# A change to a kernel

A Trainium2 kernel in raw Bass. Each change is traced through the code before it is run; then its result is given, and at the end why.

## The inputs

From the reference program:

~~~python
D_MODEL = 1024
BATCH = 1
SEQ = 512
DEPTH = 2
CTX_LEN = 256
GRID_W = 64
MIX_W = D_MODEL
FOURIER_W = MIX_W // 4
FOURIER_GROUPS = 4
FOURIER_GD = FOURIER_W // FOURIER_GROUPS
POOL_W = MIX_W // 4
POOL_WINDOWS = (2, 4, 8, 16)
POOL_GD = POOL_W // len(POOL_WINDOWS)
ATTN_W = MIX_W - FOURIER_W - POOL_W
QK_DIM = 64
V_DIM = 2 * QK_DIM
N_HEADS = ATTN_W // V_DIM
QK_W = N_HEADS * 2 * QK_DIM
Q_BLOCK = 128
ROPE_THETA = 10000.0
EPS = 1e-6
A_OFF = 0
B_OFF = A_OFF + FOURIER_W
Q_OFF = B_OFF + POOL_W
K_OFF = Q_OFF + QK_W
V_OFF = K_OFF + QK_W
G_OFF = V_OFF + ATTN_W
IN_W = G_OFF + MIX_W
HEAD_DIM = 128
RET_HEADS = D_MODEL // (2 * HEAD_DIM)
RET_DK = HEAD_DIM
RET_DV = HEAD_DIM
HGRN_HEADS = D_MODEL // (2 * HEAD_DIM)
HGRN_DK = HEAD_DIM
HGRN_DV = HEAD_DIM
RET_WIDTH = RET_HEADS * RET_DV
HGRN_WIDTH = HGRN_HEADS * HGRN_DV
MIX_WIDTH = RET_WIDTH + HGRN_WIDTH
RET_QK_W = RET_HEADS * RET_DK
HGRN_QK_W = HGRN_HEADS * HGRN_DK
IN_COLS = sum(SPLIT_SIZES)
D_FF = 2816
def setup_inputs(seed=0):
    out = dict(first_inputs(seed))
    for name, value in second_inputs(seed + 1).items():
        if name != "x":
            out[name + "_2"] = value
    return out
def setup_inputs(seed=0):
    import zlib
    import numpy as np
    out = dict(_drawn_inputs(seed))
    spreads = {}
    factors = {'norm_g': 3.99,
     'qk_norm_g': 8.0,
     'lam_vecs': 4.487,
     'subln_g': 7.383,
     'ret_norm_w_2': 26.189,
     'hgrn_norm_w_2': 27.146,
     'hgrn_lb_logits_2': 8.0,
     'norm1_w_2': 6.784,
     'norm2_w_2': 7.677,
     'ada_b_2': 3.791,
     'conv_b_2': 47.022,
     'final_norm_w_2': 7.33}
    for name, (base, spread) in spreads.items():
        noise = np.random.default_rng([zlib.crc32(name.encode()), seed]).standard_normal(out[name].shape)
        drawn = base * np.exp(spread * noise) if base else spread * noise
        out[name] = jnp.asarray(drawn.astype(out[name].dtype))
    for name, factor in factors.items():
        out[name] = (out[name] * factor).astype(out[name].dtype)
    return out
~~~

## The kernel

This version passes the check below. Parts that the changes do not touch are left out, as marked.

~~~python
import math
from collections import namedtuple
import numpy as np
import concourse.bass as bass
from concourse import mybir
F32 = mybir.dt.float32
F32R = mybir.dt.float32r
BF16 = mybir.dt.bfloat16
I32 = mybir.dt.int32
ALU = mybir.AluOpType
ACT = mybir.ActivationFunctionType
AX = mybir.AxisListType.X
P = 128
D = 1024
KT = D // P
TX = 512
TC = 256
TA = TX + TC
EPS = 1e-6
GRID_W = 64
QK = 64
# ... lines 22 to 24 left out
LEVELS = (1, 2, 4, 8, 16, 32, 64)
SLOT = FFH * P
MOD_COLS = 512
# ... lines 28 to 30 left out
HALVES = (slice(0, QK), slice(QK, P))
# ... lines 32 to 35 left out
RQ, RK, RV, RG, HQ, HF, HI, HG = range(0, 32, 4)
# ... lines 37 to 57 left out
    for which, name in enumerate(("w_pool", "w_fourier")):
# ... lines 59 to 73 left out
    half = np.kron(np.eye(2), np.ones((QK, QK)))
# ... lines 75 to 122 left out
    for half in LEVELS:
# ... lines 124 to 162 left out
class Kernel:
    def __init__(self, nc, dram):
        self.nc, self.dram = nc, dram
        self.sem = Signals(*(nc.alloc_semaphore(name) for name in SIGNALS))
# ... lines 167 to 177 left out
    def place(self, name, shape, dt=F32, at=None):
# ... lines 179 to 200 left out
        self.ps = self.nc.alloc_psum_tensor("ps", [P, 8, 512], F32)
    def place_first(self):
        low = self.lower
# ... lines 204 to 218 left out
        self.proj_r = self.place("proj_rounded", [P, 18, TA], F32R, at=room)
# ... lines 220 to 227 left out
        self.a_q = [self.place(f"a_q{m}", [P, TA], F32R) for m in (0, 1)]
        self.a_khi = [self.place(f"a_khi{m}", [P, TA], F32R) for m in (0, 1)]
# ... lines 230 to 238 left out
        self.conditions = self.place("conditions", [P, 2, D])
        self.f_cw = self.place("f_cw", [P, 2, 2, P])
        self.mod_places = [self.place_mods("in", room + 16 * 3072, 1, self.conditions),
                           self.place_mods("out", low + 40960, 1, self.conditions)]
# ... lines 243 to 288 left out
    def modulation(self, l, first, n=1):
# ... lines 290 to 292 left out
    def column(self, name, k=0, n=1):
        return self.cols[:, self.col[name] + k:self.col[name] + k + n]
    def weight_tile(self, name, l, n, first=0, k=KT):
        return self.dram[name][l].rearrange("(k p) n -> p k n", p=P)[:, first:first + k, n * P:(n + 1) * P]
    def plan_tiles(self):
        self.tiles, self.stage_tiles, s = [], {}, self.sem
# ... lines 299 to 306 left out
        for l in (0, 1):
            bank = 1
            for n in (*range(TILE_Q), *heads, *range(TILE_G, TILE_G + KT)):
                parts = []
                for first, count in LENGTHS[0 if TILE_K <= n < TILE_G else l]:
                    bank = 1 - bank
# ... lines 313 to 317 left out
        for l in (0, 1):
            heads = [tile + r for r in range(HEADS) for tile in (RQ, RK, RV)]
            for i, n in enumerate((*range(HF, HI), *range(HQ, HF), *range(HI, HG), *heads, *range(RG, HQ), *range(HG, 32))):
# ... lines 321 to 323 left out
            for half in (0, 1):
                for i in range(FFH):
                    for j, name in enumerate(("w_gate_2", "w_val_2")):
                        add(("ffn", l, half), i, KT, 1, self.weight_tile(name, l, half * FFH + i), h2, only_x(j), "v")
# ... lines 328 to 332 left out
        for u, t in enumerate(self.tiles):
            done, read, free = [], [], []
            for p, (bank, _, _) in enumerate(t.parts):
                if p + 1 < len(t.parts):
                    halves += 1
                    done.append((s.x_used, halves))
                else:
                    done.append((s.weight_used, u + 1))
                counts[t.evac] += 1
                read.append((s.evacuated_a if t.evac == "a" else s.evacuated_v, counts[t.evac]))
                free.append(occupant.get(bank))
                occupant[bank] = read[-1]
            for table, entry in ((self.part_done, done), (self.part_read, read), (self.bank_free, free)):
                table.append(entry)
            self.evacuated.append(read[-1])
        self.buffers, self.landed, self.load_after, loads = [], [], [], [0, 0, 0]
        second = self.stage_tiles["in2", 0][0]
        for u, t in enumerate(self.tiles):
            v, depth = (u - second, 2) if t.ring else (u, 3)
# ... lines 352 to 355 left out
            self.landed.append((self.weight_landed[slot], loads[slot]))
            self.load_after.append(None if v < depth else (s.weight_split, u - 1) if t.ring else (s.weight_used, u - 2))
    def last_tile(self, stage):
        return self.stage_tiles[stage][-1]
    def plan_chunks(self):
        self.chunks, self.chunks_done = {}, {}
        done, turns, landed, last = 0, {}, [0, 0], {}
        def beside(stage, i, place, source, conditions, outs):
            nonlocal done
            turn = turns[place] = turns.get(place, -1) + 1
            buffer = turn % len(self.mod_places[place][1])
            landed[buffer] += 16
            self.chunks.setdefault((stage, i), []).append(Chunk(place, buffer, (self.mod_landed[buffer], landed[buffer]),
                                                                last.get(buffer, 0), done, source, conditions, outs))
            done += len(outs)
            last[buffer] = self.chunks_done[stage] = done
        def first(stage, i, l, n, rows):
            place = ("in", "out").index(stage[0])
            beside(stage, i, place, self.dram["w_mod_turned"][l, n * P:(n + 1) * P, :], 2,
                   [(v, self.mod1[:, l, v, n:n + 1], self.column("b_mod", 24 * l + n)) for v in rows])
        n = 0
# ... lines 377 to 404 stand in the diff
    k.vector_steps += 1
    k.nc.vector.wait_ge(k.sem.vector_step, k.vector_steps)
def load_tile(k, u):
    t, sync = k.tiles[u], k.nc.sync
    if k.load_after[u]:
        sync.wait_ge(*k.load_after[u])
    sync.dma_start(k.buffers[u][0].rearrange("p (k n) -> p k n", k=t.k), t.source).then_inc(k.landed[u][0], 16)
def round_tile(k, u):
    raw, hi, _ = k.buffers[u]
    k.nc.scalar.wait_ge(*k.landed[u])
    if u >= 2:
        k.nc.scalar.wait_ge(k.sem.weight_used, u - 1)
    k.nc.scalar.activation(hi, raw, ACT.Copy).then_inc(k.sem.weight_rounded, 1)
# ... lines 418 to 421 left out
def multiply_rows(k, u, p, rows, ready=None, after=None):
    t, tensor = k.tiles[u], k.nc.tensor
    _, hi, lo = k.buffers[u]
    bank, first, count = t.parts[p]
# ... lines 426 to 429 left out
    for q in rows:
        if ready:
            ready(q)
        cut = slice(q * P, (q + 1) * P)
        for n, (w, x) in enumerate(((hi, t.pair[0]), (hi, t.pair[1]), (lo, t.pair[0]))):
            last = tensor.matmul(k.ps[:, bank, 0:count], w[:, cut], x[q][:, first:first + count],
                                 start=(q == 0 and n == 0), stop=(q == t.k - 1 and n == 2))
        if q == t.k - 1:
            last.then_inc(k.part_done[u][p][0], 1)
        if after:
            after(q)
# ... lines 441 to 455 stand in the diff
        split_tile(k, u)
def linear_tensor(k, stage, ready=None):
    for i, u in enumerate(k.stage_tiles[stage]):
        multiply_tile(k, u, ready if i == 0 else None)
def linear_scalar(k, stage, then, evacuate=None, conditions=None):
    own = k.stage_tiles[stage]
# ... lines 462 to 482 stand in the diff
    vector.wait_ge(*c.landed)
    for n, (v, out, bias) in enumerate(c.outs):
        if c.done + n:
            vector.wait_ge(k.sem.mod_done, c.done + n)
        vector.tensor_tensor_reduce(out=products[:, :], in0=w[c.buffer][:, :], in1=conditions[:, v, :], scale=1.0,
# ... lines 488 to 493 stand in the diff
    for v in rows:
        row = k.mod_places[place][0][:, v, :]
        k.nc.scalar.activation(row, row, ACT.Silu).then_inc(k.sem.condition_ready, 1)
# ... lines 497 to 504 left out
def norm_tensor(k, call, t):
# ... lines 506 to 508 left out
        last = tensor.matmul(k.ps[:, 6, q:q + 1], k.ssq[:, q * P:(q + 1) * P], k.ones[:, 0:1], start=True, stop=True)
    last.then_inc(s.norm_summed, 1)
    tensor.wait_ge(s.norm_inverted, call + 1)
    for q in range(t // P):
        over = k.roots[:, q:q + 1].broadcast_to([P, P])
        last = tensor.matmul(k.banks(4, t)[:, q * P:(q + 1) * P], over, k.ident, start=True, stop=True)
# ... lines 515 to 527 left out
def norm_root(k, call, t):
    scalar = k.nc.scalar
    scalar.wait_ge(k.sem.norm_summed, call + 1)
    scalar.activation(k.roots[:, 0:t // P], k.ps[:, 6, 0:t // P], ACT.Sqrt, bias=k.eps[:, 0:1],
                      scale=1.0 / D).then_inc(k.sem.norm_rooted, 1)
# ... lines 533 to 551 left out
        for first, count, gain, shift in segments:
# ... lines 553 to 578 left out
        for first, count, gain, shift in segments:
# ... lines 580 to 621 left out
def place_of(k, i, cut=slice(0, TA)):
    return k.proj[:, i, cut]
def key_place(k, h, cut=slice(0, TA)):
    return k.proj[:, 4 + 3 * h, cut]
def query_place(k, h, cut=slice(0, TA)):
# ... lines 627 to 649 left out
def fourier_tensor(k, l, s):
# ... lines 651 to 658 left out
    if s in (6, 9):
        g = (6, 9).index(s)
        tensor.wait_ge(*k.evacuated[k.stage_tiles["in", l][g]])
# ... lines 662 to 700 left out
    n, tensor, (first, length, g) = k.sem, k.nc.tensor, pool_parts(l)[m]
# ... lines 702 to 705 left out
def rope_tensor(k, l, h, r):
    n, tensor, at, own = k.sem, k.nc.tensor, HEADS * l + h, k.stage_tiles["in", l]
    if r in (0, 5):
# ... lines 709 to 714 left out
        for c in range((TA, SPAN[l])[j] // P):
# ... lines 716 to 744 left out
def keys_of(j):
    return (0, TA) if j < TX // P else (TX, TC)
def score_view(k, count):
    return k.banks(2, 2 * TA).rearrange("p (m n) -> p m n", m=2)[:, :, 0:count]
def score_tensor(k, l, h, j):
    n, tensor, at = k.sem, k.nc.tensor, unit(l, h, j)
    first, count = keys_of(j)
    cut = slice(j * P, (j + 1) * P)
# ... lines 753 to 755 left out
        tensor.wait_ge(n.a_prepared_v, 4 * head)
        tensor.wait_ge(n.a_prepared_g, 2 * head)
    if h == j == 0:
# ... lines 759 to 775 stand in the diff
    for h, j in scored_at(l, s - 5):
        at, (first, count) = unit(l, h, j), keys_of(j)
        tensor.wait_ge(n.p_moved, at + 1)
        if j == 0:
            tensor.wait_ge(n.v_copied, 2 * (HEADS * l + h) + 2)
        chunks = range(first // P, (first + count) // P)
        for c in chunks:
            last = tensor.matmul(k.ps[:, 6, 2 * P:3 * P], value_blocks(k, h)[:, c, :], k.a_pt[:, c, :],
                                 start=(c == chunks[0]), stop=(c == chunks[-1]))
        last.then_inc(n.headed, 1)
    for h, j in scored_at(l, s - 4):
        at, (first, count) = unit(l, h, j), keys_of(j)
# ... lines 788 to 798 left out
def norm_heads_tensor(k, l, s):
    for heads, _, summed, _, spread in HEAD_GROUPS:
# ... lines 801 to 816 left out
        last = tensor.matmul(k.ps[:, 7, at:at + 1], k.head_sq[h % 2][:, c * P:(c + 1) * P], k.ones[:, 0:1], start=True,
                             stop=True)
    last.then_inc(n.head_summed, 1)
def spread_first_head(k, l, h, p, bank):
    n, tensor, (first, count) = k.sem, k.nc.tensor, LENGTHS[l][p]
# ... lines 822 to 824 left out
    for c in range(count // P):
        at = 6 * (h % 2) + first // P + c
        last = tensor.matmul(k.ps[:, bank, c * P:(c + 1) * P], k.head_roots[:, at:at + 1].broadcast_to([P, P]), k.ident,
                             start=True, stop=True)
    last.then_inc(n.head_spread, 1)
def first_scalar(k, l):
    own = k.stage_tiles["in", l]
    for s in range(STEPS):
        i = s // 4
        if s % 4 == 2 and len(k.tiles[own[i]].parts) == 2:
            first_evacuate(k, l, i, 0)
        if s % 4 == 0:
# ... lines 837 to 844 stand in the diff
            pool_scalar(k, l, s - 23)
        h, r = head_at(s, 21, 12)
        if h is not None:
# ... lines 848 to 855 left out
def first_evacuate(k, l, i, p):
    n, scalar, u = k.sem, k.nc.scalar, k.stage_tiles["in", l][i]
    t = k.tiles[u]
    bank, first, count = t.parts[p]
    product, cut = k.ps[:, bank, 0:count], slice(first, first + count)
# ... lines 861 to 863 left out
    elif i >= 16:
        if p == 0:
            if GATE_AT[i - 16] < 16:
                scalar.wait_ge(n.headed, unit(l, (GATE_AT[i - 16] - 4) // 3, QUERIES[l] - 1) + 1)
            elif i == 22:
                scalar.wait_ge(n.mod_done, k.chunks_done["in", l])
        scalar.activation(place_of(k, GATE_AT[i - 16], cut), product, ACT.Tanh, scale=0.5).then_inc(n.gate_curved, 1)
    else:
# ... lines 872 to 875 left out
        else:
# ... lines 877 to 882 left out
            scalar.activation(place_of(k, i, cut), product, ACT.Copy,
                              scale=k.column("qk_norm_g", 2 * l + 1 - kind)).then_inc(n.evacuated_a, 1)
def fourier_scalar(k, l, s):
# ... lines 886 to 903 left out
    if l == 0 and s in (18, 19):
# ... lines 905 to 907 left out
        scalar.activation(k.f_bx[:, g, :, 0:TC], k.ps[:, 5 + g, :].rearrange("p (c n) -> p c n", c=2), ACT.Copy).then_inc(
            n.f_moved, 1)
    if l == 0 and s in (21, 22):
        g = s - 21
        scalar.wait_ge(n.f_product, 2 + g + 1)
        scalar.activation(place_of(k, g, C_), k.ps[:, 3 + g, 0:TC], ACT.Copy).then_inc(n.f_stored, 1)
def pool_scalar(k, l, m):
    if m >= 2 * parts_of(l):
        return
    n, scalar, (first, length, g) = k.sem, k.nc.scalar, pool_parts(l)[m]
    scalar.wait_ge(n.pool_product, 4 * l + m + 1)
    scalar.activation(place_of(k, 2 + g, slice(first, first + length)), k.ps[:, (2, 5, 6, 3)[m], 0:length], ACT.Copy,
                      scale=k.column("pool_scale", 2 * l + g)).then_inc(n.pool_stored, 1)
# ... lines 921 to 924 left out
        count = 2 * (TA, SPAN[l])[j] // P
# ... lines 926 to 938 left out
def prepare_scalar(k, l, h, r):
    n, scalar, at = k.sem, k.nc.scalar, HEADS * l + h
    if r == 0:
        scalar.wait_ge(n.k_scaled, 2 * at + 2)
        if h:
            scalar.wait_ge(n.scored, unit(l, h, 0))
        else:
            scalar.wait_ge(n.f_stored, 4 * l + 2 * parts_of(l))
        for m in (0, 1):
            scalar.activation(k.a_khi[m][HALVES[1 - m], :], key_place(k, h)[HALVES[m], :], ACT.Copy).then_inc(
                n.a_prepared_a, 1)
    if r == 1:
        scalar.wait_ge(n.qk_roped, 2 * at + 2)
        for m in (0, 1):
            scalar.activation(k.a_q[m][HALVES[m], 0:SPAN[l]], query_place(k, h)[HALVES[m], 0:SPAN[l]], ACT.Copy).then_inc(
                n.a_prepared_a, 1)
def attention_scalar(k, l, s):
    n, scalar = k.sem, k.nc.scalar
    for h, j in scored_at(l, s - 5):
        at = unit(l, h, j)
        scalar.wait_ge(n.headed, at + 1)
        scalar.activation(query_place(k, h, slice(j * P, (j + 1) * P)), k.ps[:, 6, 2 * P:3 * P], ACT.Copy).then_inc(
            n.head_stored, 1)
    for h, j in scored_at(l, s - 4):
        at, (first, count) = unit(l, h, j), keys_of(j)
# ... lines 964 to 969 left out
        at, (first, count) = unit(l, h, j), keys_of(j)
# ... lines 971 to 978 left out
def norm_heads_scalar(k, l, s):
    for g, (heads, squared, _, rooted, _) in enumerate(HEAD_GROUPS):
# ... lines 981 to 985 left out
def square_first_head(k, l, h):
# ... lines 987 to 993 left out
    scalar.activation(k.head_sq[h % 2][:, 0:SPAN[l]], query_place(k, h, slice(0, SPAN[l])), ACT.Square).then_inc(
# ... lines 995 to 1002 left out
def round_row(k, l, row):
    n, scalar, t = k.sem, k.nc.scalar, SPAN[l]
    scalar.wait_ge(n.row_gated, KT * l + row + 1)
    scalar.activation(k.proj_r[:, GATE_AT[row], 0:t], k.proj[:, VALUE_AT[row], 0:t], ACT.Copy).then_inc(n.row_high, 1)
def first_vector(k, l):
    own = k.stage_tiles["in", l]
    k.nc.vector.wait_ge(k.sem.rope_landed, 16)
    for s in range(STEPS):
# ... lines 1011 to 1023 left out
        if h is not None:
            prepare_vector(k, l, h, r)
        for h, j in scored_at(l, s):
            maxima_vector(k, l, h, j)
# ... lines 1028 to 1038 stand in the diff
    bank, first, count = k.tiles[u].parts[p]
    vector.wait_ge(n.gate_curved, KT * parts_of(0) * l + parts_of(l) * (i - 16) + p + 1)
    place = place_of(k, GATE_AT[i - 16], slice(first, first + count))
    vector.scalar_tensor_tensor(place, place, 1.0, k.ps[:, bank, 0:count], ALU.add, ALU.mult).then_inc(n.evacuated_v, 1)
def pool_vector(k, l, m):
# ... lines 1044 to 1046 left out
    first, length, g = pool_parts(l)[m]
    cut, edge = slice(first, first + length), 16
    low, high, whole = slice(0, 64), slice(64, P), slice(0, P)
    vector.wait_ge(*k.evacuated[k.stage_tiles["in", l][2 + g]])
# ... lines 1051 to 1057 left out
    sums = [(1, 0, -1, 0, 7, whole), (2, 1, -1, 1, 6, high if g == 0 else whole)]
    if g == 1:
        sums += [(1, 2, -2, 2, 4, whole), (2, 1, -4, 4, 0, high)]
# ... lines 1061 to 1064 left out
    for rows, src in ((low, 1), (high, 2)):
# ... lines 1066 to 1071 left out
        last = vector.tensor_tensor(mean[rows, g, cut], mean[rows, g, cut], pad[rows, 0, edge:edge + length], ALU.subtract)
# ... lines 1073 to 1081 left out
        count = 2 * SPAN[l] // P
# ... lines 1083 to 1090 left out
        place, sines = (key_place, query_place)[j](k, h, X_), k.ssq[:, X_]
# ... lines 1092 to 1099 left out
        first, count = LENGTHS[0][j]
        place = key_place(k, h, slice(first, first + count))
# ... lines 1102 to 1104 left out
def prepare_vector(k, l, h, r):
    n, vector, at, t = k.sem, k.nc.vector, HEADS * l + h, SPAN[l]
    if r == 0:
        vector.wait_ge(n.k_scaled, 2 * at + 2)
        if h:
            vector.wait_ge(n.scored, unit(l, h, 0))
        else:
            vector.wait_ge(n.f_stored, 4 * l + 2 * parts_of(l))
        for m in (0, 1):
            own = HALVES[m]
            vector.tensor_copy(k.a_khi[m][own, :], key_place(k, h)[own, :]).then_inc(n.a_prepared_v, 1)
# ... lines 1116 to 1122 left out
def maxima_vector(k, l, h, j):
    n, vector, at = k.sem, k.nc.vector, unit(l, h, j)
    st = k.a_st[:, at % 2, :]
    vector.wait_ge(n.scored, at + 1)
# ... lines 1127 to 1132 left out
    count = keys_of(j)[1]
# ... lines 1134 to 1141 left out
    for g, (heads, _, summed, rooted, spread) in enumerate(HEAD_GROUPS):
# ... lines 1143 to 1155 left out
        last = vector.scalar_tensor_tensor(k.head_roots[:, at:at + blocks], k.ps[:, 7, at:at + blocks], 1.0 / P,
                                           k.head_eps[:, at:at + blocks], ALU.mult, ALU.add)
# ... lines 1158 to 1162 left out
def scale_first_head(k, l, h, p, bank):
    n, vector, (first, count) = k.sem, k.nc.vector, LENGTHS[l][p]
    vector.wait_ge(n.head_spread, spread_place(l, h, p) + 1)
    value = query_place(k, h, slice(first, first + count))
    vector.scalar_tensor_tensor(value, value, k.small[:, 8 + l:9 + l], k.ps[:, bank, 0:count], ALU.mult, ALU.mult).then_inc(
        n.head_scaled, 1)
def gate_row(k, l, row):
    n, vector, t, u = k.sem, k.nc.vector, SPAN[l], k.stage_tiles["in", l][16 + row]
# ... lines 1171 to 1178 left out
def first_gpsimd(k, l):
    own = k.stage_tiles["in", l]
# ... lines 1181 to 1188 left out
def prepare_gpsimd(k, l, h, splits, rows):
# ... lines 1190 to 1194 left out
    for m in (0, 1):
        own = HALVES[m]
        gpsimd.wait_ge(n.a_prepared_v, 4 * at + m + 1)
        gpsimd.tensor_tensor(k.proj_r[own, 4 + 3 * h, :], key_place(k, h)[own, :], k.a_khi[m][own, :].bitcast(F32),
                             ALU.subtract).then_inc(n.a_prepared_g, 1)
        gpsimd.wait_ge(n.a_prepared_g, 2 * at + m + 1)
def rest_of_row(k, l, row):
    n, gpsimd, t = k.sem, k.nc.gpsimd, SPAN[l]
    gpsimd.wait_ge(n.row_high, KT * l + row + 1)
    gpsimd.tensor_tensor(k.proj_r[:, VALUE_AT[row], 0:t], k.proj[:, VALUE_AT[row], 0:t],
                         k.proj_r[:, GATE_AT[row], 0:t].bitcast(F32), ALU.subtract).then_inc(n.row_low, 1)
def first_out_tensor(k, l):
    n, own = k.sem, k.stage_tiles["out", l]
# ... lines 1208 to 1223 left out
def first_out_scalar(k, l):
    own = k.stage_tiles["out", l]
    square_first_head(k, l, 3)
# ... lines 1227 to 1234 stand in the diff
    for p in range(parts_of(l)):
        scale_first_head(k, l, 3, p, 2 + p)
    gate_row(k, l, KT - 1)
    settle_vector(k, k.nc.vector.memset(k.ssq[:, 0:SPAN[l]], 0.0))
    linear_vector(k, ("out", l), first_residual(k, l))
def first_out_gpsimd(k, l):
    own = k.stage_tiles["out", l]
# ... lines 1242 to 1245 left out
def start_sync(k):
    s, sync, dram = k.sem, k.nc.sync, k.dram
    sync.dma_start(k.cols[:, :], dram["columns"]).then_inc(s.columns_landed, 16)
    sync.dma_start(k.lamv[:, :, :, :].rearrange("p l a k -> p (l a k)"),
                   dram["lam_vecs"].rearrange("l a k -> (l a k)").rearrange("(o n) -> o n", o=1).broadcast_to(
                       [P, 512])).then_inc(s.lam_landed, 16)
    for half in (0, 1):
        rows = slice(half * KT // 2, (half + 1) * KT // 2)
        sync.dma_start(k.xT[:, rows, :], dram["tokens"][:, rows, :]).then_inc((s.x_landed0, s.x_landed1)[half], 16)
    sync.dma_start(k.squares[:, :, :], dram["squares"]).then_inc(s.consts_landed, 16)
    for j in range(MOD_SLOTS):
# ... lines 1257 to 1262 stand in the diff
    sync.dma_start(k.wblk[:, :, :, :, :], dram["group_weights"]).then_inc(s.group_weights_landed, 16)
    sync.wait_ge(s.first_mod_product, len(MOD_ORDER))
def load_first_chunk(k, j):
    c = MOD_ORDER[j]
    source = k.dram["w_mod_first"].rearrange("(k p) n -> p k n", p=P)[:, :, c * MOD_COLS:(c + 1) * MOD_COLS]
    k.nc.sync.dma_start(k.mod_chunks[j % MOD_SLOTS][:, :, :], source).then_inc(k.first_mod_landed[j], 16)
# ... lines 1269 to 1295 left out
def first_mod_vector(k, half):
    s, vector = k.sem, k.nc.vector
    vector.wait_ge(s.first_mod_turned, 2 * half + 2)
    for v in (0, 1):
        for which in (0, 1):
            at = 8 * which + 4 * half
            bank = 16 * half + 8 * which + v
            last = vector.tensor_tensor(k.mod1[:, 0, v, at:at + 4], k.ps[:, half, bank:bank + 8:2],
                                        k.column("b_mod", at, 4), ALU.add)
# ... lines 1305 to 1307 left out
def start_scalar(k):
    s, scalar = k.sem, k.nc.scalar
    scalar.wait_ge(s.columns_landed, 16)
    scalar.activation(k.act_c[:, :], k.column("c", 0, 16), ACT.Silu).then_inc(s.conditions_ready, 1)
# ... lines 1312 to 1315 left out
def start_vector(k):
# ... lines 1317 to 1327 left out
    for l in range(2):
        vector.tensor_scalar(sub_gain[:, l:l + 1], k.column("subln_g", l), 1.0 - init[l], None, ALU.mult)
    for q in range(KT):
        vector.wait_ge((s.x_landed0, s.x_landed1)[q // 4], 16)
        add_squares(k, k.xT[:, q, :], slice(0, TA), k.square[:, :], q == KT - 1)
    vector.wait_ge(s.lam_exp, 1)
    for l in range(2):
        last = vector.scalar_tensor_tensor(lam[:, l:l + 1], dots[:, 2 * l + 1:2 * l + 2], -init[l],
                                           dots[:, 2 * l:2 * l + 1], ALU.add, ALU.subtract)
    last.then_inc(s.lam_ready, 1)
def first_norm_segments(k, l):
    return [(0, TX, k.norm_gain[:, l, 0, :], k.mod1[:, l, 0, 0:8]),
            (TX, TC, k.norm_gain[:, l, 1, :], k.mod1[:, l, 1, 0:8])]
def first_norm_gain(k, l, first, n):
    s, vector = k.sem, k.nc.vector
    for v in range(2):
        vector.scalar_tensor_tensor(k.norm_gain[:, l, v, first:first + n], k.mod1[:, l, v, 8 + first:8 + first + n], 1.0,
                                    k.column("norm_g", 8 * l + first, n), ALU.add, ALU.mult).then_inc(s.norm_gain_ready, 1)
# ... lines 1346 to 1370 stand in the diff
        for v, (bank, first, count) in enumerate(t.parts):
            x = k.xT[:, t.n, first:first + count]
            vector.wait_ge(*k.part_done[u][v])
            vector.scalar_tensor_tensor(x, k.ps[:, bank, 0:count], k.mod1[:, l, v, 16 + t.n:17 + t.n], x, ALU.mult,
# ... lines 1375 to 1378 left out
def bounds_vector(k):
    s, vector = k.sem, k.nc.vector
    lg, e = k.column("hgrn_lb_logits_2", 0, 8), k.small[:, 16:24]
# ... lines 1382 to 1384 left out
        last = vector.tensor_tensor(e[:, 4 * l:4 * l + 4], lg[:, 4 * l:4 * l + 4], mx, ALU.subtract)
# ... lines 1386 to 1390 left out
        last = vector.tensor_tensor(e[:, 4 * l:4 * l + 4], e[:, 4 * l:4 * l + 4], tot, ALU.mult)
# ... lines 1392 to 1395 left out
def bounds_scalar(k):
    scalar = k.nc.scalar
    scalar.wait_ge(k.sem.bound_max, 1)
# ... lines 1399 to 1405 stand in the diff
    if j == 0:
        vector.wait_ge(s.bounds_ready, 1)
        settle_vector(k, vector.tensor_scalar(k.keep, k.bounds[:, l, :], -1.0, 1.0, ALU.mult, ALU.add))
# ... lines 1409 to 1411 left out
def second_start_sync(k):
    s, sync = k.sem, k.nc.sync
    sync.wait_ge(s.weight_used, k.last_tile(("out", 1)) + 1)
    sync.wait_ge(s.mod_done, k.chunks_done["out", 1])
    sync.dma_start(k.rope2[:, :, :], k.dram["rope_half"]).then_inc(s.second_tables_landed, 16)
    sync.dma_start(k.decay[:, :, :], k.dram["decay"]).then_inc(s.second_tables_landed, 16)
    sync.dma_start(k.masks[:, :], k.dram["level_masks"]).then_inc(s.second_tables_landed, 16)
def second_residual(k, l, gate, squares):
    def evacuate(u):
        t, vector = k.tiles[u], k.nc.vector
        x = k.xT[:, t.n, X_]
        vector.wait_ge(k.sem.weight_used, u + 1)
# ... lines 1424 to 1435 left out
def mixer_tensor(k, l, ready):
    own = k.stage_tiles["in2", l]
    for i, u in enumerate(own):
        multiply_tile(k, u, ready if i == 0 else None, lambda q: q == 3 and mixer_tensor_middle(k, l, i))
        mixer_tensor_end(k, l, i)
def mixer_tensor_middle(k, l, i):
    s, tensor, own, at = k.sem, k.nc.tensor, k.stage_tiles["in2", l], HEADS * l
    if i == 8:
        tensor.wait_ge(s.g_key, at + HEADS)
        tensor.wait_ge(*k.evacuated[own[7]])
        for c in range(16):
            cut = slice(c * P, (c + 1) * P)
# ... lines 1448 to 1489 left out
def mixer_tensor_end(k, l, i):
    s, tensor, at = k.sem, k.nc.tensor, HEADS * l
    if 9 <= i < 16:
        j = i - 9
        half, bank = LEVELS[j], level_bank(j)
# ... lines 1495 to 1552 left out
def sum_head(k, l, n):
    s, tensor, done = k.sem, k.nc.tensor, 8 * l
    tensor.wait_ge(s.m_squared, done + n + 1)
# ... lines 1556 to 1558 left out
        last = tensor.matmul(k.ps[:, 2, 4 * n + q:4 * n + q + 1], square_place(k, n)[:, q * P:(q + 1) * P], k.ones[:, 0:1],
                             start=True, stop=True)
    last.then_inc(s.m_summed, 1)
def spread_head(k, l, n):
    s, tensor, done = k.sem, k.nc.tensor, 8 * l
    tensor.wait_ge(s.m_inverted, 2 * l + n // 4 + 1)
    if n >= 3:
        tensor.wait_ge(s.m_scaled, done + n - 2)
    for q in range(TX // P):
        last = tensor.matmul(k.ps[:, 3 + n % 3, q * P:(q + 1) * P], k.roots[:, 4 * n + q:4 * n + q + 1].broadcast_to([P, P]),
# ... lines 1569 to 1572 left out
def head_gain(k, l, n):
    return k.column("hgrn_norm_w_2", HEADS * l + n) if n < HEADS else k.column("ret_norm_w_2", HEADS * l + n - HEADS)
# ... lines 1575 to 1577 left out
    return (n + HEADS) % (2 * HEADS)
def mixer_scalar(k, l):
    own = k.stage_tiles["in2", l]
    for i, u in enumerate(own):
# ... lines 1582 to 1589 stand in the diff
    s, scalar, u = k.sem, k.nc.scalar, k.stage_tiles["in2", l][i]
    t, at = k.tiles[u], HEADS * l
    product, h = k.ps[:, t.parts[0][0], :], t.n % 4
    scalar.wait_ge(s.weight_used, u + 1)
    if HF <= t.n < HI:
        cut = slice(h * TX, (h + 1) * TX)
        scalar.activation(k.f[:, cut], product, ACT.Sigmoid)
        last = scalar.activation(k.key[:, cut], product, ACT.Sigmoid, scale=-1.0)
    elif HQ <= t.n < HF:
        last = scalar.activation(k.g_q[:, h * TX:(h + 1) * TX], product, ACT.Silu)
    elif HI <= t.n < HG:
        last = scalar.activation(k.g_v[:, h, :, :].rearrange("p c n -> p (c n)"), product, ACT.Copy)
    elif t.n < RK:
        last = scalar.activation(k.r_out[:, h, :], product, ACT.Copy)
    elif t.n < RV:
        if h >= 2:
            scalar.wait_ge(s.r_rotated, 2 * (at + h - 1))
        last = scalar.activation(k.raw_k[h % 2][:, :], product, ACT.Copy)
    elif t.n < RG:
        if h >= 2:
# ... lines 1610 to 1617 stand in the diff
    s, scalar, at = k.sem, k.nc.scalar, HEADS * l
    if 9 <= i < 13:
        h = i - 9
        scalar.wait_ge(s.g_v_turned, at + h + 1)
# ... lines 1622 to 1649 left out
    if i in (23, 27):
        group = (23, 27).index(i)
        scalar.wait_ge(s.m_summed, 8 * l + 4 * group + 4)
        cut = slice(16 * group, 16 * group + 16)
# ... lines 1654 to 1675 left out
def mixer_vector(k, l):
    s, vector, own, at = k.sem, k.nc.vector, k.stage_tiles["in2", l], HEADS * l
    vector.wait_ge(s.second_tables_landed, 48)
    settle_vector(k, vector.memset(k.g_diag[:, :], 0.0))
    for i in range(len(own)):
        if 1 <= i < 5:
            decay_keys(k, l, i - 1)
        if i == 8:
# ... lines 1684 to 1686 left out
            vector.copy_predicated(k.g_diag[:, :].rearrange("p (c n) -> p c n", n=P),
                                   k.masks[:, 0:P].rearrange("p (o n) -> p o n", o=1).broadcast_to([P, 16, P]),
# ... lines 1689 to 1712 left out
            gate_head(k, l, 1)
            rest_of_head(k, l, 4)
            rest_of_head(k, l, 5)
        if i == 31:
# ... lines 1717 to 1724 stand in the diff
def decay_keys(k, l, h):
    vector, cut = k.nc.vector, slice(h * TX, (h + 1) * TX)
    vector.wait_ge(*k.evacuated[k.stage_tiles["in2", l][h]])
    vector.scalar_tensor_tensor(k.f[:, cut], k.key[:, cut], k.bounds[:, l, h:h + 1], k.f[:, cut], ALU.mult, ALU.add)
    vector.tensor_scalar(k.key[:, cut], k.key[:, cut], k.keep[:, h:h + 1], None, ALU.mult).then_inc(k.sem.g_key, 1)
def grow_level(k, l, j):
    s, vector, half = k.sem, k.nc.vector, LEVELS[j]
    f, keys, queries = (x[:, :].rearrange("p (b t) -> p b t", t=2 * half) for x in (k.f, k.key, k.g_q))
# ... lines 1733 to 1735 left out
    vector.tensor_tensor(queries[:, :, half:], queries[:, :, half:], f[:, :, half - 1:half].broadcast_to(shape), ALU.mult)
    settle_vector(k, vector.tensor_tensor(keys[:, :, 0:half], keys[:, :, 0:half],
                                          f[:, :, 2 * half - 1:].broadcast_to(shape), ALU.mult))
    vector.tensor_tensor(f[:, :, 2 * half - 1:], f[:, :, 2 * half - 1:], f[:, :, half - 1:half], ALU.mult).then_inc(
        s.g_grown, 1)
def take_level(k, l, j):
    s, vector, half = k.sem, k.nc.vector, LEVELS[j]
    shape = [P, 16, QK // half, half]
    vector.wait_ge(s.g_taken, 8 * l + j + 1)
    vector.copy_predicated(
        k.g_diag[:, :].rearrange("p (c b t) -> p c b t", c=16, t=2 * half)[:, :, :, half:],
        k.masks[:, P + QK * j:P + QK * j + QK].rearrange("p (o b t) -> p o b t", o=1, t=half).broadcast_to(shape),
        k.banks(level_bank(j), 1024).rearrange("p (c b t) -> p c b t", c=16, t=half)).then_inc(s.g_taken, 1)
def grow_far(k, l):
    s, vector = k.sem, k.nc.vector
    f, keys, queries = (x[:, :].rearrange("p (b t) -> p b t", t=2 * P) for x in (k.f, k.key, k.g_q))
# ... lines 1752 to 1754 left out
    vector.tensor_tensor(queries[:, :, P:], queries[:, :, P:], f[:, :, P - 1:P].broadcast_to(shape), ALU.mult)
    vector.tensor_tensor(keys[:, :, 0:P], keys[:, :, 0:P], f[:, :, 2 * P - 1:].broadcast_to(shape), ALU.mult).then_inc(
        s.g_far_grown, 1)
def rotate(k, l, r, j):
    s, vector, own = k.sem, k.nc.vector, k.stage_tiles["in2", l]
# ... lines 1760 to 1762 left out
    before = 2 * (HEADS * l + r) + j
    if before:
        vector.wait_ge(s.r_rotated, before)
    for half, other in (HALVES, HALVES[::-1]):
        last = vector.tensor_tensor(k.r_t[half, :], raw[other, :], k.rope2[other, 1, :], ALU.mult)
# ... lines 1768 to 1787 left out
def gate_head(k, l, n):
    s, vector, value, own = k.sem, k.nc.vector, head_value(k, n), k.stage_tiles["in2", l]
# ... lines 1790 to 1798 left out
def ffn_scalar(k, l, half):
    s, scalar = k.sem, k.nc.scalar
    def evacuate(u):
        i = k.tiles[u].n
        if u % 2 == 0:
            scalar.wait_ge(s.weight_used, u + 1)
            if i:
                scalar.wait_ge(*k.evacuated[u - 1])
            scalar.activation(k.conv[:, :], k.ps[:, 0, :], ACT.Identity, bias=k.column("conv_b_2", 22 * l + half * FFH + i),
                              scale=k.column("conv_w_2", 66 * l + 44 + half * FFH + i)).then_inc(s.conv_linear, 1)
        else:
            scalar.wait_ge(*k.evacuated[u - 1])
            scalar.activation(k.conv[:, :], k.conv[:, :], ACT.Silu).then_inc(s.conv_silu, 1)
    return evacuate
def ffn_vector(k, l, half):
    s, vector = k.sem, k.nc.vector
    def evacuate(u):
# ... lines 1816 to 1824 left out
        else:
            vector.wait_ge(s.conv_silu, n)
            vector.wait_ge(s.weight_used, u + 1)
# ... lines 1828 to 1839 left out
def final_sync(k):
    s, sync = k.sem, k.nc.sync
    for q in range(0, KT, 2):
        sync.wait_ge(s.final_scaled, q + 2)
        sync.dma_start(k.dram["out"][:, q:q + 2, :], k.final_y[:, q:q + 2, :]).then_inc(s.out_stored, 16)
# ... lines 1845 to 1847 left out
def tensor_program(k):
# ... lines 1849 to 1855 left out
    for l in range(2):
# ... lines 1857 to 1860 left out
        for half in (0, 1):
            linear_tensor(k, ("ffn", l, half), norm_ready(k, 3 + 2 * l) if half == 0 else None)
# ... lines 1863 to 1865 left out
def vector_program(k):
    vector = k.nc.vector
    start_vector(k)
    for l in range(2):
        t = SPAN[l]
        if l:
            vector.wait_ge(k.sem.mod_done, k.chunks_done["in", 0])
            first_norm_gain(k, 1, 0, KT)
            vector.wait_ge(k.sem.norm_gain_ready, 6)
        norm_vector(k, l, TA, first_norm_segments(k, l), k.norm_tmp, k.norm_h, (k.h_hi, k.h_lo),
# ... lines 1876 to 1879 left out
    for l in range(2):
# ... lines 1881 to 1887 left out
        for half in (0, 1):
            linear_vector(k, ("ffn", l, half), ffn_vector(k, l, half))
# ... lines 1890 to 1894 left out
def scalar_program(k):
    start_scalar(k)
    def gains(half):
        if half:
            first_mod_scalar(k, 1)
            round_tile(k, 0)
        k.nc.scalar.wait_ge(k.sem.norm_gain_ready, 2 * half + 2)
    for l in range(2):
# ... lines 1903 to 1905 left out
        norm_scalar(k, l, TA, first_norm_segments(k, l), k.norm_tmp, (k.h_hi, k.h_lo), None if l else gains)
        if l == 0:
            silu_conditions(k, 0, 0, (0, 1))
# ... lines 1909 to 1911 left out
    for l in range(2):
        round_tile(k, first_tile(k, ("in2", l)))
        k.nc.scalar.wait_ge(k.sem.layer_vectors_ready, 2 * l + 1)
        norm_scalar(k, 2 + 2 * l, TX, second_norm_segments(k, l, 0), k.norm_tmp2, k.h2)
        k.heads_before = 8 * l
        mixer_scalar(k, l)
        linear_scalar(k, ("out2", l), True)
# ... lines 1919 to 1925 stand in the diff
    for l in range(2):
        norm_gpsimd(k, l, TA, k.norm_h, (k.h_hi, k.h_lo), None if l else lambda: split_tile(k, 0))
        first_gpsimd(k, l)
        first_out_gpsimd(k, l)
    for l in range(2):
# ... lines 1931 to 1935 left out
        for half in (0, 1):
            linear_gpsimd(k, ("ffn", l, half), True)
            linear_gpsimd(k, ("down", l, half), half == 0)
def sync_program(k):
    sync = k.nc.sync
# ... lines 1941 to 1953 stand in the diff
    import concourse.bacc as bacc
    from concourse.bass_utils import run_bass_kernel_spmd as run
    nc = bacc.Bacc("TRN2", target_bir_lowering=False, num_devices=1)
    arrays = lay_out(inputs)
    dram = {k: nc.dram_tensor(f"in_{k}", v.shape, mybir.dt.from_np(v.dtype), kind="ExternalInput").ap()
            for k, v in arrays.items()}
    dram["out"] = nc.dram_tensor("out", (P, KT, TX), F32, kind="ExternalOutput").ap()
    k = Kernel(nc, dram)
# ... lines 1962 to 1967 left out
    return np.ascontiguousarray(r.results[0]["out"].transpose(2, 1, 0).reshape(1, TX, D))
~~~

## The check

Each version is built for the chip and then run in the instruction-level simulator with its race detector on. The run must end, and the outputs must be finite and agree with the reference within bounds. A version can fail by a data race, a semaphore race, a deadlock, NaN or inf, wrong values, a read of memory that it has not written, or a refusal by the build. The simulator fills memory that was never written with NaN and refuses most reads of bytes that still belong to an earlier tile.

## Change 1, to the kernel above

~~~diff
--- before.py
+++ after.py
@@ -377,28 +377,31 @@
         def second(stage, i):
             nonlocal n
             place = ("in", "out", "in2", "ffn").index(stage[0])
-            beside(stage, i, place, self.dram["ada_w_turned"][n // 48, n % 48 * P:(n % 48 + 1) * P, :], (3, 3, 4, 5)[place],
+            beside(stage, i, place, self.dram["ada_w_turned"][n // 48, n % 48 * P:(n % 48 + 1) * P, :],
+                   3 if place < 2 else 2 + place + 2 * stage[1],
                    [((1, 1, 0, 0)[place], self.mod2[:, n:n + 1], self.column("ada_b_2", n))])
             n += 1
         early = [(0, 16 + c) for c in range(8)] + [(1, c) for c in range(16)]
         for i, (l, c) in enumerate(early):
-            first(*((("in", 0), i + 1) if i < 20 else (("out", 0), i - 20)), l, c, (0, 1))
+            first(*((("in", 0), i + 1) if i < 20 else (("out", 0), i - 19)), l, c, (0, 1))
         for i in range(1, 21):
             if i <= 8:
                 first(("in", 1), i, 1, 15 + i, (0,))
             else:
                 second(("in", 1), i)
-            if i % 2:
-                second(("in", 1), i)
-        for i in range(7):
+        for i in range(1, 8):
             second(("out", 1), i)
-        for i in range(24):
-            second(("in2", 0), max(i, 2))
-        for half in (0, 1):
-            for i in range(3, 22):
-                second(("ffn", 0, half), i)
-                if i >= 19 + half:
-                    second(("ffn", 0, half), i)
+        for l in (0, 1):
+            for i in range(24):
+                second(("in2", l), max(i, 3))
+            for half in (0, 1):
+                for i in range(4, 22, 2):
+                    if n < (96 if l else 64):
+                        second(("ffn", l, half), i)
+                if l == 0 and half:
+                    for i in range(5, 13, 2):
+                        if n < 64:
+                            second(("ffn", l, half), i)
         assert n == 96, n
 def settle_vector(k, instruction):
     instruction.then_inc(k.sem.vector_step, 1)
@@ -441,15 +444,9 @@
 def multiply_tile(k, u, ready=None, after=None):
     for p in range(len(k.tiles[u].parts)):
         multiply_rows(k, u, p, range(k.tiles[u].k), ready, after)
-def linear_sync(k, stage, conditions=None):
-    own = k.stage_tiles[stage]
-    for i, u in enumerate(own):
+def linear_sync(k, stage):
+    for u in k.stage_tiles[stage]:
         load_tile(k, u)
-        if conditions and i == 1:
-            k.nc.sync.wait_ge(k.sem.weight_used, own[0] + 1)
-            load_condition(k, conditions, 0, 2)
-        for c in k.chunks.get((stage, i), ()):
-            load_chunk(k, c)
 def linear_gpsimd(k, stage, then):
     own = k.stage_tiles[stage]
     for u in own[1:] + ([own[-1] + 1] if then else []):
@@ -462,21 +459,27 @@
     for i, u in enumerate(own):
         if u != own[-1] or then:
             round_tile(k, u + 1)
-        if conditions and i == 2:
-            silu_conditions(k, *conditions)
+        if conditions and i == 3:
+            silu_conditions(k, *conditions, (0,))
         if evacuate:
             evacuate(u)
+        if conditions and i == 1:
+            k.nc.scalar.wait_ge(k.sem.weight_used, own[0] + 1)
+            scalar_load_condition(k, conditions[0], 0, 2)
+        load_chunks(k, stage, i + 1)
 def linear_vector(k, stage, evacuate=None):
     for i, u in enumerate(k.stage_tiles[stage]):
         if evacuate:
             evacuate(u)
-        for c in k.chunks.get((stage, i), ()):
-            sum_chunk(k, c)
-def load_chunk(k, c):
-    sync = k.nc.sync
-    if c.free:
-        sync.wait_ge(k.sem.mod_done, c.free)
-    sync.dma_start(k.mod_places[c.place][1][c.buffer][:, :], c.source).then_inc(c.landed[0], 16)
+        sum_chunks(k, stage, i)
+def load_chunks(k, stage, i):
+    for c in k.chunks.get((stage, i), ()):
+        if c.free:
+            k.nc.scalar.wait_ge(k.sem.mod_done, c.free)
+        k.nc.scalar.dma_start(k.mod_places[c.place][1][c.buffer][:, :], c.source).then_inc(c.landed[0], 16)
+def sum_chunks(k, stage, i):
+    for c in k.chunks.get((stage, i), ()):
+        sum_chunk(k, c)
 def sum_chunk(k, c):
     vector, (conditions, w, products) = k.nc.vector, k.mod_places[c.place]
     vector.wait_ge(k.sem.condition_ready, c.conditions)
@@ -488,6 +491,11 @@
                                     scalar=bias, op0=ALU.mult, op1=ALU.add, accum_out=out).then_inc(k.sem.mod_done, 1)
 def load_condition(k, place, v, which):
     k.nc.sync.dma_start(k.mod_places[place][0][:, v, :], k.dram["conditions"][which:which + 1, :].broadcast_to(
+        [P, D])).then_inc(k.sem.condition_landed, 16)
+def scalar_load_condition(k, place, v, which, done=0):
+    if done:
+        k.nc.scalar.wait_ge(k.sem.mod_done, done)
+    k.nc.scalar.dma_start(k.mod_places[place][0][:, v, :], k.dram["conditions"][which:which + 1, :].broadcast_to(
         [P, D])).then_inc(k.sem.condition_landed, 16)
 def silu_conditions(k, place, earlier, rows):
     k.nc.scalar.wait_ge(k.sem.condition_landed, 16 * (earlier + len(rows)))
@@ -759,17 +767,28 @@
         tensor.wait_ge(n.pool_stored, 4 * l + 2 * parts_of(l))
     else:
         tensor.wait_ge(n.exped, 2 * at)
-    for m, bank, column, b, w in SCORE_PIECES[j >= TX // P]:
-        out, keys = k.ps[:, bank, column:column + w], slice(first + b, first + b + w)
-        tensor.matmul(out, k.a_q[m][:, cut], k.a_khi[m][:, keys], start=True, stop=False)
-        if (m, bank, w) == (1, 3, TC) and count == TA:
-            tensor.wait_ge(n.scored_third, k.score_thirds)
-        last = tensor.matmul(out, k.a_q[m][HALVES[m], cut], k.proj_r[HALVES[m], 4 + 3 * h, keys], start=False, stop=True)
-        if (m, bank) == (0, 3):
-            last.then_inc(n.scored_third, 1)
+    *pieces, last = SCORE_PIECES[j >= TX // P]
+    def view(piece):
+        _, bank, column, b, w = piece
+        return k.ps[:, bank, column:column + w], slice(first + b, first + b + w)
+    def high(piece, start):
+        out, keys = view(piece)
+        return tensor.matmul(out, k.a_q[piece[0]][:, cut], k.a_khi[piece[0]][:, keys], start=start, stop=not start)
+    def low(piece, start):
+        out, keys = view(piece)
+        own = HALVES[piece[0]]
+        return tensor.matmul(out, k.a_q[piece[0]][own, cut], k.proj_r[own, 4 + 3 * h, keys], start=start, stop=not start)
+    for piece in pieces:
+        high(piece, True)
+    for i, piece in enumerate(reversed(pieces)):
+        done = low(piece, False)
+        if i == 0:
+            done.then_inc(n.scored_third, 1)
             k.score_thirds += 1
-    last.then_inc(n.scored, 1)
-SCORE_PIECES = (((0, 3, 0, TX, TC), (0, 2, 0, 0, TX), (1, 4, 0, TC, TX), (1, 3, TC, 0, TC)),
+    tensor.wait_ge(n.scored_third, k.score_thirds)
+    low(last, True)
+    high(last, False).then_inc(n.scored, 1)
+SCORE_PIECES = (((0, 2, 0, 0, TX), (1, 4, 0, TC, TX), (0, 3, 0, TX, TC), (1, 3, TC, 0, TC)),
                 ((0, 2, 0, 0, TC), (1, 3, TC, 0, TC)))
 def attention_tensor(k, l, s):
     n, tensor = k.sem, k.nc.tensor
@@ -837,8 +856,12 @@
             if s:
                 first_evacuate(k, l, i - 1, len(k.tiles[own[i - 1]].parts) - 1)
             round_tile(k, own[i] + 1)
-        if l and s == 5:
+        if l and s == 6:
+            scalar_load_condition(k, 0, 1, 2, k.chunks_done["out", 0])
+        if l and s == 14:
             silu_conditions(k, 0, 2, (1,))
+        if s % 4 == 1:
+            load_chunks(k, ("in", l), i)
         attention_scalar(k, l, s)
         fourier_scalar(k, l, s)
         if 23 <= s < 27:
@@ -1028,11 +1051,8 @@
         norm_heads_vector(k, l, s)
         if s in (69, 73, 77, 81, 85, 89, 93):
             gate_row(k, l, (s - 69) // 4)
-        chunks = k.chunks.get((("in", l), i), ())
-        if s % 4 == 1 and len(chunks) == 2:
-            sum_chunk(k, chunks[0])
-        if s % 4 == 3 and chunks:
-            sum_chunk(k, chunks[-1])
+        if s % 4 == 3:
+            sum_chunks(k, ("in", l), i)
     gate_vector(k, l, 23, len(k.tiles[own[23]].parts) - 1)
 def gate_vector(k, l, i, p):
     n, vector, u = k.sem, k.nc.vector, k.stage_tiles["in", l][i]
@@ -1227,8 +1247,10 @@
     round_tile(k, own[1])
     root_first_heads(k, l, 2)
     round_row(k, l, KT - 1)
-    for u in own[1:] if l == 0 else own[1:-1]:
-        round_tile(k, u + 1)
+    for i, u in enumerate(own):
+        load_chunks(k, ("out", l), i)
+        if i and (l == 0 or i < KT - 1):
+            round_tile(k, u + 1)
 def first_out_vector(k, l):
     vary_first_heads(k, l, 2, (3,))
     invert_first_heads(k, l, 2)
@@ -1257,6 +1279,8 @@
         load_first_chunk(k, j)
     sync.wait_ge(s.first_mod_product, 1)
     load_first_chunk(k, MOD_SLOTS)
+    for u in (0, 1):
+        load_tile(k, u)
     for v in (0, 1):
         load_condition(k, 0, v, v)
     sync.dma_start(k.rope[:, :, :], dram["rope_axial"]).then_inc(s.rope_landed, 16)
@@ -1346,25 +1370,13 @@
 def first_sync(k, l):
     s, sync, own = k.sem, k.nc.sync, k.stage_tiles["in", l]
     for i, u in enumerate(own):
-        load_tile(k, u)
-        if i == 1:
+        if l or i > 1:
+            load_tile(k, u)
+        if i == 2:
             sync.wait_ge(s.weight_used, own[0] + 1)
             sync.dma_start(k.dft_x[:, :, :, :], k.dram["dft_x"]).then_inc(s.tables_landed, 16)
             sync.dma_start(k.dft_ctx[:, :, :, :], k.dram["dft_ctx"]).then_inc(s.tables_landed, 16)
             sync.dma_start(k.inv_count[:, :, :], k.dram["inv_count"]).then_inc(s.tables_landed, 16)
-            if l:
-                sync.wait_ge(s.mod_done, k.chunks_done["out", 0])
-                load_condition(k, 0, 1, 2)
-        for c in k.chunks.get((("in", l), i - 1), ()):
-            load_chunk(k, c)
-def first_out_sync(k, l):
-    own = k.stage_tiles["out", l]
-    for i, u in enumerate(own):
-        load_tile(k, u)
-        if i == 1:
-            k.nc.sync.wait_ge(k.sem.weight_used, own[0])
-        for c in k.chunks.get((("out", l), i - 1), ()):
-            load_chunk(k, c)
 def first_residual(k, l):
     def evacuate(u):
         t, vector, whole = k.tiles[u], k.nc.vector, slice(0, SPAN[l])
@@ -1399,7 +1411,7 @@
     scalar.activation(k.small[:, 16:24], k.small[:, 16:24], ACT.Exp).then_inc(k.sem.bound_exp, 1)
 def layer_vectors(k, l, j):
     s, vector = k.sem, k.nc.vector
-    vector.wait_ge(s.mod_done, k.chunks_done[((("out", 1), ("in2", 0)), (("ffn", 0, 1), ("ffn", 0, 1)))[l][j]])
+    vector.wait_ge(s.mod_done, k.chunks_done[((("out", 1), ("in2", 0)), (("ffn", 0, 1), ("in2", 1)))[l][j]])
     vector.scalar_tensor_tensor(k.gains2[:, 8 * j:8 * j + 8], k.modulation(l, (SC1, SC2)[j], 8), 1.0,
                                 k.column(("norm1_w_2", "norm2_w_2")[j], 8 * l, 8), ALU.add, ALU.mult).then_inc(
         s.layer_vectors_ready, 1)
@@ -1582,8 +1594,11 @@
         round_tile(k, u + 1)
         mixer_scalar_products(k, l, i)
         mixer_evacuate(k, l, i)
-        if l == 0 and i == 1:
-            silu_conditions(k, 2, 3, (0,))
+        if i == 0:
+            scalar_load_condition(k, 2, 0, 2)
+        if i == 2:
+            silu_conditions(k, 2, 3 + 2 * l, (0,))
+        load_chunks(k, ("in2", l), i + 1)
     for n in (1, 2, 3):
         round_head(k, l, n)
 def mixer_evacuate(k, l, i):
@@ -1610,8 +1625,8 @@
             scalar.wait_ge(s.r_v_turned, at + h - 1)
         last = scalar.activation(k.raw_v[h % 2][:, :], product, ACT.Copy)
     else:
-        if l == 0 and t.n == RG:
-            scalar.wait_ge(s.mod_done, k.chunks_done["in2", 0])
+        if t.n == RG:
+            scalar.wait_ge(s.mod_done, k.chunks_done["in2", l])
         last = scalar.activation((k.gate_r if t.n < HQ else k.gate_h)[:, h, :], product, ACT.Silu)
     last.then_inc(s.evacuated_a, 1)
 def mixer_scalar_products(k, l, i):
@@ -1717,8 +1732,7 @@
             gate_head(k, l, 2)
             for n in (6, 7, 0):
                 rest_of_head(k, l, n)
-        for c in k.chunks.get((("in2", l), i), ()):
-            sum_chunk(k, c)
+        sum_chunks(k, ("in2", l), i)
     gate_head(k, l, 3)
     for n in (1, 2, 3):
         rest_of_head(k, l, n)
@@ -1919,7 +1933,7 @@
         k.nc.scalar.wait_ge(k.sem.layer_vectors_ready, 2 * l + 2)
         norm_scalar(k, 3 + 2 * l, TX, second_norm_segments(k, l, 1), k.norm_tmp2, k.h2)
         for half in (0, 1):
-            linear_scalar(k, ("ffn", l, half), True, ffn_scalar(k, l, half), (3, 4, (0,)) if l == half == 0 else None)
+            linear_scalar(k, ("ffn", l, half), True, ffn_scalar(k, l, half), None if half else (3, 4 + 2 * l))
             linear_scalar(k, ("down", l, half), half == 0)
     norm_root(k, 6, TX)
 def gpsimd_program(k):
@@ -1941,13 +1955,13 @@
     start_sync(k)
     for l in range(2):
         first_sync(k, l)
-        first_out_sync(k, l)
+        linear_sync(k, ("out", l))
     second_start_sync(k)
     for l in range(2):
-        linear_sync(k, ("in2", l), 2 if l == 0 else None)
+        linear_sync(k, ("in2", l))
         linear_sync(k, ("out2", l))
         for half in (0, 1):
-            linear_sync(k, ("ffn", l, half), 3 if l == half == 0 else None)
+            linear_sync(k, ("ffn", l, half))
             linear_sync(k, ("down", l, half))
     final_sync(k)
 def kernel(**inputs):
~~~

### Trace

1. The hunks in order.
 - `plan_chunks`: condition counts per place, chunk positions for `out`, `in`, `in2` and `ffn`, and a second layer of `in2`/`ffn`.
 - `linear_sync`, `first_sync`, `first_out_sync`: chunk and condition loads leave the sync queue.
 - `linear_scalar`, `load_chunks`, `first_scalar`, `first_out_scalar`, `mixer_scalar`: the same loads are issued from scalar, into `mod_places[..]`, with semaphores `mod_landed` and `condition_landed`.
 - `linear_vector`, `first_vector`, `mixer_vector`: `sum_chunks` replaces the loops over `mod_done`.
 - `score_tensor`: reordered pieces in banks 2, 3, 4, with `scored_third`.
 - `start_sync`: tiles 0 and 1 are loaded early.
 - `layer_vectors`, the `RG` wait and the programs: new counts.

2. Does the assert hold? `("in",1)` calls `second` for i = 9..20, 12 calls. `("out",1)` has 7, n = 19. `("in2",0)` has 24, n = 43. `range(4,22,2)` gives 4, 6, .., 20, nine values: `("ffn",0,0)` takes n to 52 and `("ffn",0,1)` to 61. Then `for i in range(5,13,2)` with `n < 64` adds i = 5, 7, 9, n = 64. `("in2",1)` takes n to 88, `("ffn",1,0)` adds 8, n = 96, and `("ffn",1,1)` adds none. `assert n == 96` passes.

3. Do the condition counts agree? The formula gives 3 for `in`/`out` and, by `2 + place + 2 * stage[1]`, 4, 5, 6, 7 for in2 layer 0, ffn layer 0, in2 layer 1, ffn layer 1. `silu_conditions` waits for `16 * (earlier + len(rows))`: earlier 2 then 3, 4, 5, 6, one row each, so 48, 64, 80, 96, 112. Loads follow the same sequence, each adding 16, and each silu is waited on before the next load of the program order is reached. `condition_ready` then reaches 3 through 7, which agrees.

4. Does `score_tensor` break a PSUM group? For `count == TA`, `pieces` are bank 2, bank 4 and bank 3 columns 0..255; `last` is bank 3 columns 256..511. All three highs start. Lows run reversed, so bank 3's first group stops first and increments `scored_third`. The Trainium skill's PSUM page says a `first_mm` clears the bits of the whole bank, so an open group there would lose its sum. Here the first group is already stopped when `low(last, True)` starts, and its data is untouched.

 Row tiles in bank 3: the m = 0 low reads rows 0..63 and the m = 1 low reads rows 64..127; `tensor.wait_ge(n.scored_third, k.score_thirds)` stands between them. The other adjacent half-row lows are in banks 4 and 2. For context queries, `pieces` is one entry in bank 2, the increment happens once, `score_thirds` grows by one, so the wait is satisfiable. `scored` is on the final matmul, and matmuls complete in order.

5. Are the new scalar loads ordered at `in2`? Four chunks share position 3 (`max(i, 3)`). Scalar at i = 2 runs `silu_conditions`, then `load_chunks(.., 3)`. A later one of the four may wait for a buffer's `mod_done`, hence for vector's i = 3. Vector there needs `decay_keys(2)`, which needs tile 2 evacuated; `mixer_evacuate(k, l, 2)` comes before the load on scalar. No cycle is visible. The condition load at i = 0 follows `scalar.wait_ge(s.weight_used, u + 1)` inside `mixer_evacuate`, the same guard the sync version used.

6. Tiles 0 and 1 are now loaded before `sync.wait_ge(s.first_mod_product, len(MOD_ORDER))`. Could their raw buffers share bytes with `mod_chunks` still being read? The placing lines are left out; no printed line shows an overlap, so it remains a residual risk. `first_sync` skips `i` 0 and 1 for l = 0, so there is no double load.

7. Now the order of chunks at `("ffn",0,1)`. `beside` stamps each chunk in plan order: `Chunk(place, buffer, .., last.get(buffer, 0), done, ..)` followed by `done += len(outs)`. Say done is d on entering this half. Plan order gives:
 - i = 4: d; i = 6: d+1; i = 8: d+2; .. ; i = 18: d+7; i = 20: d+8
 - then i = 5: d+9; i = 7: d+10; i = 9: d+11.
 The engines do not visit them in that order: both `load_chunks` and `sum_chunks` take `k.chunks.get((stage, i), ())` as i rises: 4, 5, 6, 7, 8, 9, 10, ...

 Is the mismatch harmless? `sum_chunk` holds `if c.done + n: vector.wait_ge(k.sem.mod_done, c.done + n)`. Vector at i = 4 waits for d and makes d+1. At i = 5 it waits for `mod_done >= d+9`. The shown increment of `mod_done` is the `tensor_tensor_reduce` in `sum_chunk` itself, one per chunk, on vector. The eight missing increments belong to i = 6, 8, .., 20, all behind this wait on the same queue. The Trainium skill's PSUM page gives VectorE as strict FIFO, so nothing can pass.

8. Could `c.free` or `landed` alter that? On scalar, `load_chunks(k, stage, i + 1)` for the i = 5 chunk waits for `mod_done >= c.free`. Its buffer's previous user in plan order is one of the late chunks: with one buffer i = 20, free = d+9; with two, i = 18, free = d+8. After i = 4 the count is only d+1, so scalar stops here too, before the load of i = 6. If there were many buffers scalar could get past, but vector's wait at d+9 still cannot be met. The removed plan appended positions in nondecreasing i (the doubled ones next to their twin), so plan order and queue order agreed; the appended odd loop ends that agreement.

9. Is every other stage monotone? `in2` by `max(i, 3)` is nondecreasing. `("in",0)` uses 1..20, then `("out",0)` uses 1..4. `("in",1)` uses 1..20 once each, `("out",1)` 1..7, `("ffn",0,0)` and `("ffn",1,0)` rise by twos. The fault is at `("ffn",0,1)` alone. Its tiles number 22 (`add` runs FFH = 11 times two), so i = 5 and i = 6 both occur.

10. Weighing: the early tile loads are a possible hazard whose placement is not printed. The wait at `("ffn",0,1)`, i = 5, is impossible to satisfy on any schedule: vector and, with few buffers, scalar both stand for ever, and later FFN and output work depends on them. The forecast is a run that never ends.

Verdict before the run: it deadlocks (chance of passing: 3 in 100).

### Result

The version deadlocked.

~~~text
DeadlockException: Deadlock detected!
simulate(): machine quiescent with 17 timeline(s) still parked — deadlock:
  core 0 I-1172: parked on SemWait { wait: SyncWait { sync_type: semaphore, id: 119, ant_name: Some("weight_rounded"), wait_mode: sem_ge_imm, wait_value: Some(141), wait_reg: None }, receive_overhead_ns: 35 }
  core 0 I-13926: parked on SemWait { wait: SyncWait { sync_type: semaphore, id: 127, ant_name: Some("mod_done"), wait_mode: sem_ge_imm, wait_value: Some(116), wait_reg: None }, receive_overhead_ns: 4 }
  core 0 I-17007: parked on SemWait { wait: SyncWait { sync_type: semaphore, id: 227, ant_name: Some("conv_silu"), wait_mode: sem_ge_imm, wait_value: Some(14), wait_reg: None }, receive_overhead_ns: 11 }
[cut]
~~~

## Trying a fix

Steps 7 and 8 found this fault. With d = 108 and two buffers, scalar's `mod_done` wait for 116 is the i = 5 chunk's `c.free`. That stops the i = 5 Silu, vector's `conv_silu` 14. Planning positions in rising order matches every queue.

~~~diff
--- before.py
+++ after.py
@@ -396,11 +396,8 @@
                 second(("in2", l), max(i, 3))
             for half in (0, 1):
-                for i in range(4, 22, 2):
+                odd = range(5, 13, 2) if l == 0 and half else ()
+                for i in sorted((*range(4, 22, 2), *odd)):
                     if n < (96 if l else 64):
                         second(("ffn", l, half), i)
-                if l == 0 and half:
-                    for i in range(5, 13, 2):
-                        if n < 64:
-                            second(("ffn", l, half), i)
         assert n == 96, n
 def settle_vector(k, instruction):
~~~

The second half of layer 0 plans 12 chunks at 4 to 12, 14, 16 and 18, so n still reaches 64 and later counts stay. Each `c.free` and `c.done` now names sums at earlier positions, which scalar has already let vector reach. The main risk is layer 1: its condition reloads and chunk places in `in2` and `ffn` have not yet run, and their placement is left out. A pass is still the likelier outcome. Chance of passing: 77 in 100.

The patched version passed the check.

The run bears out rising order: the stage that hung now ends, and layer 1's chunks and condition reloads, the forecast's main risk, finish inside the check (the patched version was not run on a chip). The patch cures the fault. All twelve chunks and their loads from scalar stay, the last at position 18 instead of 20. Putting the three extra chunks at positions that already have one, each planned next to its twin as the removed plan did for its doubled ones, would also keep the order; that form was not run.

## Why change 1 failed

The rule comes from the code: a queue runs in program order, so a wait must be met by increments that are not behind it. Before the change, `range(3, 22)` with each doubled chunk beside its twin made plan order equal visit order, which protected these waits. A chip would hang as well: the Trainium skill's page on debugging hangs lists unsatisfiable semaphore waits as a cause.

The trace in hindsight. The forecast was right; steps 7 and 8 decided it. Step 7 is false on where vector stood: "At i = 5 it waits for `mod_done >= d+9`". That wait exists, but vector parks earlier, in the evacuation of the same tile, since scalar has already stopped. The counts in steps 2, 3 and 9 recount correctly. Step 1 misnames what `sum_chunks` replaces: code that took its entries from `k.chunks`, not loops over `mod_done`. Step 6 rested on left-out placing lines; the patched version keeps those early loads of tiles 0 and 1 and the simulator raised no objection, which settles nothing about a chip. Step 8's buffer number was a conditional; the printed wait fits two buffers.

To carry over. When a plan stamps cumulative semaphore counts in the order it is built, but engines visit its entries by index, check that any change to the plan, an added loop included, keeps each wait within the counts that earlier visits can reach, as equal orders do here; run the first out-of-order entry by hand on both the loading and the summing engine.
